# A change to a kernel

A Trainium2 kernel in raw Bass. Each change is traced through the code before it is run; then its result is given, and at the end why.

## The inputs

From the reference program:

~~~python
D_MODEL = 2048
BATCH = 1
SEQ = 128
DEPTH = 1
DEC_BATCH = 1
DEC_SEQ = 256
PAST_LEN = 128
GRID_W = 64
HEAD_DIM = 128
D_MIX = D_MODEL
D_ATTN = D_MIX // 2
D_CONV = D_MIX - D_ATTN
N_HEADS = D_ATTN // HEAD_DIM
N_KV_HEADS = 2
GQA_GROUP = N_HEADS // N_KV_HEADS
D_KV = N_KV_HEADS * HEAD_DIM
CONV_WIDTH = 3
N_EXPERTS = 16
EC_CAPACITY_FACTOR = 2
D_FF_EXPERT = D_MODEL // 2
Q_BLOCK = 128
ROPE_THETA = 10000.0
RMS_EPS = 1e-6
D_IN_PROJ = D_ATTN + 2 * D_KV + 3 * D_CONV
N_MOD = 6
kernel_name = "hybrid_attn_shortconv_ec_moe_dit_step"
_drawn_inputs = setup_inputs
def setup_inputs(seed: int = 0) -> dict:
    key = jax.random.key(seed)
    ks = jax.random.split(key, 24)
    f32 = jnp.float32
    nrm = lambda k, shape, s: jax.random.normal(k, shape, f32) * s
    d_in_s = D_MODEL ** -0.5
    return {
        "x_prompt": nrm(ks[0], (BATCH, SEQ, D_MODEL), 1.0),
        "x_sample": nrm(ks[1], (DEC_BATCH, DEC_SEQ, D_MODEL), 1.0),
        "cache_k": nrm(ks[2], (DEC_BATCH, DEPTH, PAST_LEN, N_KV_HEADS, HEAD_DIM), 1.0),
        "cache_v": nrm(ks[3], (DEC_BATCH, DEPTH, PAST_LEN, N_KV_HEADS, HEAD_DIM), 1.0),
        "c": nrm(ks[4], (DEC_BATCH, D_MODEL), 1.0),
        "c_ctx": nrm(ks[5], (D_MODEL,), 1.0),
        "w_ada": nrm(ks[6], (DEPTH, D_MODEL, N_MOD * D_MODEL), 0.5 * d_in_s),
        "b_ada": nrm(ks[7], (DEPTH, N_MOD * D_MODEL), 0.02),
        "g_norm1": 1.0 + nrm(ks[8], (DEPTH, D_MODEL), 0.02),
        "w_in": nrm(ks[9], (DEPTH, D_MODEL, D_IN_PROJ), d_in_s),
        "g_q": 1.0 + nrm(ks[10], (DEPTH, HEAD_DIM), 0.02),
        "g_k": 1.0 + nrm(ks[11], (DEPTH, HEAD_DIM), 0.02),
        "conv_w": nrm(ks[12], (DEPTH, CONV_WIDTH, D_CONV), CONV_WIDTH ** -0.5),
        "g_attn_out": 1.0 + nrm(ks[13], (DEPTH, D_ATTN), 0.02),
        "g_conv_out": 1.0 + nrm(ks[14], (DEPTH, D_CONV), 0.02),
        "w_out": nrm(ks[15], (DEPTH, D_MIX, D_MODEL), D_MIX ** -0.5),
        "g_norm2": 1.0 + nrm(ks[16], (DEPTH, D_MODEL), 0.02),
        "w_router": nrm(ks[17], (DEPTH, D_MODEL, N_EXPERTS), d_in_s),
        "w_gate": nrm(ks[18], (DEPTH, N_EXPERTS, D_MODEL, D_FF_EXPERT), d_in_s),
        "w_up": nrm(ks[19], (DEPTH, N_EXPERTS, D_MODEL, D_FF_EXPERT), d_in_s),
        "w_down": nrm(ks[20], (DEPTH, N_EXPERTS, D_FF_EXPERT, D_MODEL), D_FF_EXPERT ** -0.5),
    }
def setup_inputs(seed=0):
    import zlib
    import numpy as np
    out = dict(_drawn_inputs(seed))
    spreads = {}
    factors = {'g_norm1': 2.997, 'g_q': 8.0, 'g_attn_out': 8.0, 'g_conv_out': 8.0, 'g_norm2': 8.0}
    for name, (base, spread) in spreads.items():
        noise = np.random.default_rng([zlib.crc32(name.encode()), seed]).standard_normal(out[name].shape)
        drawn = base * np.exp(spread * noise) if base else spread * noise
        out[name] = __import__('jax').numpy.asarray(drawn.astype(out[name].dtype))
    for name, factor in factors.items():
        out[name] = (out[name] * factor).astype(out[name].dtype)
    return out
~~~

## The kernel

This version passes the check below. Parts that the changes do not touch are left out, as marked.

~~~python
from contextlib import ExitStack
import numpy as np
import concourse.bass as bass
from concourse import mybir
F32 = mybir.dt.float32
F32R = mybir.dt.float32r
ALU = mybir.AluOpType
ACT = mybir.ActivationFunctionType
AX_X = mybir.AxisListType.X
P = 128
D = 2048
KC = D // P
T_CTX, T_LAT = 128, 256
T = T_CTX + T_LAT
NT = T // P
HD = 128
NH, NKV = 8, 2
# ... lines 18 to 22 left out
D_KV = NKV * HD
D_IN = D_ATTN + 2 * D_KV + 3 * D_CONV
N_MOD = 6
NE = 16
FF = D // 2
FC = FF // P
CAP_CTX, CAP_LAT = 2 * T_CTX // NE, 2 * T_LAT // NE
CAP = CAP_CTX + CAP_LAT
PAIRS = NE // 2
ES = 64
PW = 2 * ES
# ... lines 34 to 36 left out
SLOT = 4096
BLK = 512
UC = 256
UNIT = 8 * UC
RAW = 3
PARTS = 2
BANK = 512
COLS = [(0, T_CTX), (T_CTX, T)]
C_ID, C_ROPE, C_IOTA = 0, P, P + 256
C_ALL = C_IOTA + ES
V_C, V_CTX, V_G1, V_G2, V_GA, V_GC, V_TAP = 0, 16, 32, 48, 64, 72, 80
V_ALL = V_TAP + 3 * CCH
MATS = [("g", 0), ("u", 0), ("g", 1), ("d", 0), ("u", 1), ("d", 1)]
# ... lines 50 to 56 stand in the diff
          y_prompt, y_sample, state_k, state_v):
    with ExitStack() as ctx:
        def sb(name, shape):
            return ctx.enter_context(nc.sbuf_tensor(name, shape, F32))
        def sem(name):
            return ctx.enter_context(nc.semaphore(name))
        def here():
            return -(-nc.sbuf_base // 32) * 32
        ring_at = here()
        ring = sb("ring", [P, RING, SLOT])
        res = sb("res", [P, KC * T])
        hid_at = here()
        hid = sb("hid", [P, KC * T])
        mix_at = here()
        mix = sb("mix", [P, KC * T])
        def parts_at(name, n, at):
            return nc.alloc_sbuf_tensor_at(name, [P, n], F32R, offset=at)
        raw = ring[:, 0:2, :].rearrange("p s n -> p (s n)")[:, 0:RAW * UNIT]
# ... lines 75 to 86 left out
        xT = res[:, :].rearrange("p (k t) -> p k t", k=KC)
# ... lines 88 to 90 left out
        h2_rows = x_rows
        y_rows = x_rows
# ... lines 93 to 124 left out
        ada_buf = [ring[:, 7, 0:D], ring[:, 7, D:2 * D]]
        sq2, ssum2 = sq, ssum[0]
        rt = ring[:, 1, :]
# ... lines 128 to 133 left out
        ident = sb("ident", [P, P])
        iota = sb("iota", [P, ES])
        early = sb("early", [P, 32 * KC + KC * NE + P + 256])
        cond = early[:, 0:32 * KC].rearrange("p (k n) -> p k n", k=KC)
        wr = early[:, 32 * KC:32 * KC + KC * NE].rearrange("p (k e) -> p k e", k=KC)
        ones = early[:, 32 * KC + KC * NE:32 * KC + KC * NE + P]
        rope = early[:, 32 * KC + KC * NE + P:]
        give = early[:, 0:9 * ES].rearrange("p (t s) -> p t s", t=NT)
        pick = early[:, 9 * ES:15 * ES]
        vecT = sb("vecT", [P, V_ALL])
        biasT = sb("biasT", [P, N_MOD * KC])
# ... lines 145 to 152 stand in the diff
            assert moe_at[0] <= KC * T
            return hid[:, moe_at[0] - n:moe_at[0]]
        xs = moe_piece(KC * PW).rearrange("p (k s) -> p k s", k=KC)
        act = moe_piece(BANK)
        actT = moe_piece(BANK)
        y_sb = [moe_piece(2 * BANK), moe_piece(2 * BANK)]
        giveT = [moe_piece(T), moe_piece(T)]
        psum = ctx.enter_context(nc.psum_tensor("psum", [P, 8, BANK], F32))
        bank = [psum[:, i, :] for i in range(8)]
        small_in, cache_in, wr_in = sem("small_in"), sem("cache_in"), sem("wr_in")
        x_in = [sem(f"x_in{n}") for n in range(NT)]
        w_landed = [sem(f"w_landed{n}") for n in range(4)]
        w_used = sem("w_used")
        raw_landed = [sem(f"raw_landed{n}") for n in range(RAW)]
        hi_ready, lo_ready, unit_used = sem("hi_ready"), sem("lo_ready"), sem("unit_used")
        h_hi, h_parts_ready = sem("h_hi"), sem("h_parts_ready")
        normed, mix_hi = sem("normed"), sem("mix_hi")
        ada_landed = [sem("ada_landed0"), sem("ada_landed1")]
        ada_free = sem("ada_free")
        moe_landed = [sem(f"moe_landed{n}") for n in range(RING)]
        moe_used = sem("moe_used")
        set_up, vec_turned, vec_ready, cond_ready = sem("set_up"), sem("vec_turned"), sem("vec_ready"), sem("cond_ready")
        x_turned, x_out_dve, x_out_act = sem("x_turned"), sem("x_out_dve"), sem("x_out_act")
        sq_ready, sq_added, sums_done = sem("sq_ready"), sem("sq_added"), sem("sums_done")
        var_ready, std_ready = sem("var_ready"), sem("std_ready")
        gains_ready, mod_rows_out, mod_turned, mod_read = sem("gains_ready"), sem("mod_rows_out"), sem("mod_turned"), sem("mod_read")
        h_dve, h_act = sem("h_dve"), sem("h_act")
        qkv_acc, qkv_out = sem("qkv_acc"), sem("qkv_out")
        conv_acc, conv_out = sem("conv_acc"), sem("conv_out")
        qk_ready, qk_turned, qkT_ready = sem("qk_ready"), sem("qk_turned"), sem("qkT_ready")
        score_done, max_ready, exp_done, prob_ready = sem("score_done"), sem("max_ready"), sem("exp_done"), sem("prob_ready")
        prob_turned, probT_ready, o_done, o_out = sem("prob_turned"), sem("probT_ready"), sem("o_done"), sem("o_out")
        osq_ready, osq_added = sem("osq_ready"), sem("osq_added")
        csq_ready, csq_added = sem("csq_ready"), sem("csq_added")
        mix_ready = sem("mix_ready")
        out_acc, x1_ready = sem("out_acc"), sem("x1_ready")
        sq2_ready, sq2_added = sem("sq2_ready"), sem("sq2_added")
        h2n_ready, h2_act, h2_dve = sem("h2n_ready"), sem("h2_act"), sem("h2_dve")
        logits_done, logits_out, logits_turned, shifted, exp2_done, aff_ready = sem("logits_done"), sem("logits_out"), sem("logits_turned"), sem("shifted"), sem("exp2_done"), sem("aff_ready")
# ... lines 192 to 200 stand in the diff
        ada_rows = w_ada[0]
        in_rows = w_in[0].rearrange("(k p) n -> p k n", p=P)
        out_rows = w_out[0].rearrange("(k p) n -> p k n", p=P)
        gate_rows = w_gate.rearrange("a e d f -> (a e d) f")
        up_rows = w_up.rearrange("a e d f -> (a e d) f")
        down_rows = w_down.rearrange("a e f d -> (a e f) d")
        o_b = D_ATTN + 2 * D_KV
        o_c, o_u = o_b + D_CONV, o_b + 2 * D_CONV
        N_ADA1 = KC
        U_QKV = 2 * o_b // UC
        U_CONV = 2 * 3 * D_CONV // UC
        U_OUT = 2 * D // UC
# ... lines 213 to 218 stand in the diff
            def link(self, ins):
                self.n += 1
                ins.then_inc(self.s, 1)
                self.eng.wait_ge(self.s, self.base + self.n)
            def enter(self, i, per):
                self.n0, self.per, self.base = self.n, per, i * per
            def leave(self, trips):
# ... lines 226 to 229 left out
        def _(sp):
            for n in range(NT):
                src = x_prompt[0] if n == 0 else x_sample[0, (n - 1) * P:n * P, :]
                sp.dma_start(x_rows[:, n, :], src).then_inc(x_in[n], 16)
            sp.wait_ge(small_in, 16 * 11)
            for n in range(4):
                sp.dma_start(ring[:, n, :], ada_rows[n * P:(n + 1) * P, 0:SLOT]).then_inc(w_landed[n], 16)
            with sp.Fori(1, N_ADA1 // 4) as i:
                for n in range(4):
                    sp.wait_ge(w_used, 4 * i + (n - 3))
                    sp.dma_start(ring[:, n, :], ada_rows[bass.ds(i * 4 * P + n * P, P), 0:SLOT]).then_inc(w_landed[n], 16)
            def unit_load(u, src, half, col, more=0):
                if u >= RAW:
                    sp.wait_ge(lo_ready, more + (u - RAW + 1))
                elif u == RAW - 1:
                    sp.wait_ge(w_used, N_ADA1 - 2)
                elif u == 0:
                    sp.wait_ge(w_used, N_ADA1 - 3)
                sp.dma_start(raw_unit(u).rearrange("p (k n) -> p k n", n=UC), src[:, 8 * half:8 * half + 8, bass.ds(col, UC)])\
                    .then_inc(raw_landed[u % RAW], 16)
            for u in range(U_QKV):
                unit_load(u, in_rows, u % 2, u // 2 * UC)
            with sp.Fori(0, D_CONV // UC) as i:
                for j in range(6):
                    unit_load(U_QKV + j, in_rows, j % 2, i * UC + (o_u, o_c, o_b)[j // 2], 6 * i)
            for j, (b, half) in enumerate(OUT_UNITS):
                unit_load(U_QKV + U_CONV + j, out_rows, half, b * UC)
# ... lines 257 to 268 stand in the diff
                    sp.wait_ge(ada_free, 2 + 64)
                if ORDER[q] == 0:
                    sp.wait_ge(lo_ready, U_ALL)
                if ORDER[q] == 2:
                    sp.wait_ge(unit_used, U_ALL)
                if ORDER[q] == 3:
                    sp.wait_ge(sums_done, 4)
                if ORDER[q] == 1:
                    sp.wait_ge(routed, 1)
                expert_load(0, q)
            with sp.Fori(0, PAIRS - 1) as i:
                for j in range(PER_PAIR):
                    sp.wait_ge(moe_used, PER_PAIR * i + (j + 1))
                    expert_load(i + (j + RING) // PER_PAIR, (j + RING) % PER_PAIR)
            for j in range(PER_PAIR - RING):
                sp.wait_ge(moe_used, PER_PAIR * (PAIRS - 1) + j + 1)
                expert_load(PAIRS - 1, j + RING)
            for q in range(4):
                cols = slice(q * BLK, (q + 1) * BLK)
                sp.wait_ge(last_out, NT * (q + 1))
                sp.dma_start(y_prompt[0, :, cols], y_rows[:, 0, cols]).then_inc(y_stored, 16)
                sp.dma_start(y_sample[0, :, cols].rearrange("(n p) d -> p n d", p=P), y_rows[:, 1:NT, cols]).then_inc(y_stored, 16)
            sp.wait_ge(y_stored, 16 * 8)
# ... lines 292 to 302 left out
        def _(pe):
            def mm(out, lhsT, rhs, start, stop):
                return nc.tensor.matmul(out, lhsT, rhs, start=start, stop=stop, skip_group_check=True)
            pe.wait_ge(small_in, 16 * 11)
            nc.tensor.transpose(bank[1][:, 0:V_ALL], vec_rows, ident[0:V_ALL, 0:V_ALL])
            nc.tensor.transpose(bank[2][:, 0:N_MOD * KC], bias_rows, ident[0:N_MOD * KC, 0:N_MOD * KC]).then_inc(vec_turned, 1)
# ... lines 309 to 330 left out
            for k in range(N_ADA1):
# ... lines 332 to 335 left out
                if k == 4:
                    pe.wait_ge(ada_free, 2)
                    pe.wait_ge(sq_added, KC)
                    mm(bank[3][:, 0:T], ones, ssum1, True, True).then_inc(sums_done, 1)
# ... lines 340 to 357 left out
            for u in range(U_QKV):
                b, half = u // 2, u % 2
# ... lines 360 to 437 left out
            for s in range(U_CONV):
# ... lines 439 to 461 left out
                if s == 21:
                    pe.wait_ge(osq_added, 2 * NH)
                    mm(bank[3][:, 0:T], ones, ssum[0], True, True).then_inc(sums_done, 1)
            def mixed(hh, k):
                return ap[:, hh, k, :] if k < AC else cp[:, hh, k - AC, :]
            for n in range(4):
                b, half = OUT_UNITS[n]
                u = U_QKV + U_CONV + n
                pe.wait_ge(lo_ready, u + 1)
                for j in range(2):
# ... lines 472 to 478 left out
                    if n == 0 and j == 0:
                        pe.wait_ge(csq_added, CCH)
                        mm(bank[4][:, 0:T], ones, ssum[1], True, True).then_inc(sums_done, 1)
# ... lines 482 to 501 left out
            mm(bank[3][:, 0:T], ones, sq2[1], False, True).then_inc(sums_done, 1)
            pe.wait_ge(wr_in, 16)
            for k in range(KC):
# ... lines 505 to 509 left out
                last = mm(bank[4][j:j + NE, 0:T], wr[:, k, :], hT[:, k, :], k < 4, k >= KC - 4)
            last.then_inc(logits_done, 1)
            def rows_free(g):
                if g >= 4:
                    pe.wait_ge(rows_out, g - 3)
# ... lines 515 to 519 left out
            for t in range(NT):
                last = nc.tensor.transpose(bank[3][:, t * P:(t + 1) * P], lg_parts[:, t * P:(t + 1) * P], ident[:, :])
            last.then_inc(logits_turned, 1)
            turn_groups(range(1, 8), rows_src, rows_banks, rows_turned, rows_free)
            pe.wait_ge(aff_ready, 1)
            for t in range(NT):
                last = nc.tensor.transpose(bank[3][0:NE, t * P:(t + 1) * P], lg[:, t, :], ident[:, :])
            last.then_inc(aff_turned, 1)
            turn_groups(range(8, 12), rows_src, rows_banks, rows_turned, rows_free)
            pe.wait_ge(rank_ready, 1)
# ... lines 530 to 621 stand in the diff
            a = act_e
            ch = Chain(a, act_chain)
            def copy(out, in_):
                return nc.scalar.activation(out, in_, ACT.Copy)
            a.dma_start(ident[:, :], consts[:, C_ID:C_ID + P]).then_inc(small_in, 16)
            a.dma_start(rope, consts[:, C_ROPE:C_ROPE + 256]).then_inc(small_in, 16)
            a.dma_start(iota[:, :], consts[:, C_IOTA:C_IOTA + ES]).then_inc(small_in, 16)
            for src, row, n in ((c, V_C, 16), (c_ctx.rearrange("(a d) -> a d", a=1), V_CTX, 16), (g_norm1, V_G1, 16),
                                (g_norm2, V_G2, 16), (g_attn_out, V_GA, AC), (g_conv_out, V_GC, CCH)):
                a.dma_start(vec_rows[row:row + n, :], src[0].rearrange("(k p) -> k p", p=P)).then_inc(small_in, 16)
# ... lines 632 to 635 left out
            nc.scalar.activation(cond[:, :, 0], vecT[:, V_CTX:V_CTX + KC], ACT.Silu)
            nc.scalar.activation(cond[:, :, 1], vecT[:, V_C:V_C + KC], ACT.Silu).then_inc(cond_ready, 1)
            for g in range(1, 12, 2):
                a.wait_ge(x_turned, g + 1)
                t, kk = g // 4, g % 4 * 4
# ... lines 641 to 644 left out
            for k in range(KC):
                if k >= 2:
                    a.wait_ge(sq_added, k - 1)
                nc.scalar.activation(sq1[k % 2], xT[:, k, :], ACT.Square).then_inc(sq_ready, 1)
# ... lines 649 to 654 left out
            def hi_part(u):
# ... lines 656 to 658 left out
                copy(w_part(u, 0), raw_unit(u)).then_inc(hi_ready, 1)
# ... lines 660 to 662 left out
            for k in range(1, KC, 2):
# ... lines 664 to 668 left out
                copy(hp[:, 0, k - 1, :], xhatT[:, k - 1, :]).then_inc(h_hi, 1)
                a.wait_ge(h_act, k // 2 + 1)
                copy(hp[:, 0, k, :], xhatT[:, k, :]).then_inc(h_hi, 1)
# ... lines 672 to 678 left out
            for u in range(U_QKV):
# ... lines 680 to 683 left out
                if u % 2:
                    b = u // 2
                    for t in range(NT):
# ... lines 687 to 690 left out
                        dst = kv_rows[:, t, (b - 4) * UC:(b - 3) * UC] if b >= 4 else q_rows[:, t, b * UC:(b + 1) * UC]
                        copy(dst, bank[1 + NT * (b % 2) + t][:, 0:UC]).then_inc(qkv_out, 1)
# ... lines 693 to 697 left out
            for s in range(U_CONV + 1):
# ... lines 699 to 736 left out
                if 0 <= n < 2 * NH:
                    lo, hi = COLS[0 if n < NH else 1]
# ... lines 739 to 741 left out
                    nc.scalar.activation(sq[0][:, lo:hi], mixT[:, n % NH, lo:hi], ACT.Square).then_inc(osq_ready, 1)
# ... lines 743 to 745 left out
                if s == 22:
                    root(ssum[0])
                    a.wait_ge(state_out, 32)
                    for k in range(AC):
                        a.wait_ge(normed, k + 1)
                        copy(ap[:, 0, k, :], mixT[:, k, :]).then_inc(mix_hi, 1)
            root(ssum[1])
            for k in range(CCH):
# ... lines 754 to 756 left out
                copy(cp[:, 0, k, :], mixT[:, AC + k, :]).then_inc(mix_hi, 1)
                if k == 1:
                    hi_part(U_QKV + U_CONV + 2)
            def sq2_chunk(c):
# ... lines 761 to 763 left out
                nc.scalar.activation(sq2[c % 2], xT[:, c, :], ACT.Square).then_inc(sq2_ready, 1)
# ... lines 765 to 771 left out
            for k in range(KC):
                if k % 3 < 2:
                    a.wait_ge(h2n_ready, k + 1)
                    for n, (lo, hi) in enumerate(COLS):
                        last = nc.scalar.activation(hT[:, k, lo:hi], hT[:, k, lo:hi], ACT.Identity,
                                                    scale=gain[:, 1, k, n:n + 1], bias=mod3[:, 3 * KC + k, n:n + 1])
                    last.then_inc(h2_act, 1)
            a.wait_ge(shifted, 1)
            nc.scalar.activation(lg, lg, ACT.Exp).then_inc(exp2_done, 1)
            rows_banks = [bank[5], bank[6], bank[7], bank[1]]
            for g in range(12):
                a.wait_ge(rows_turned, g + 1)
                kk = g % 4 * BLK
                copy(h2_rows[:, g // 4, kk:kk + BLK], rows_banks[g % 4][:, :]).then_inc(rows_out, 1)
            def xs_copy(i):
# ... lines 787 to 815 stand in the diff
            tt, ts, stt = nc.vector.tensor_tensor, nc.vector.tensor_scalar, nc.vector.scalar_tensor_tensor
            copy = nc.vector.tensor_copy
            v.wait_ge(vec_turned, 1)
            copy(vecT[:, :], bank[1][:, 0:V_ALL])
            copy(biasT[:, :], bank[2][:, 0:N_MOD * KC]).then_inc(vec_ready, 1)
            for g in range(0, 12, 2):
                v.wait_ge(x_turned, g + 1)
                t, kk = g // 4, g % 4 * 4
                copy(xT[:, kk:kk + 4, t * P:(t + 1) * P], bank[4 + g % 4][:, :].rearrange("p (j t) -> p j t", j=4))\
                    .then_inc(x_out_dve, 1)
            for k in range(KC):
                v.wait_ge(sq_ready, k + 1)
                if k == 0:
                    copy(ssum1, sq1[0]).then_inc(sq_added, 1)
                else:
                    v.wait_ge(sq_added, k)
                    tt(ssum1, ssum1, sq1[k % 2], ALU.add).then_inc(sq_added, 1)
            roots = [0]
            def invert_root(out, sums, n):
                roots[0] += 1
                ts(out, sums, 1.0 / n, EPS, ALU.mult, ALU.add).then_inc(var_ready, 1)
# ... lines 837 to 844 left out
            def lo_part(u):
                v.wait_ge(hi_ready, u + 1)
                tt(w_part(u, 1), raw_unit(u), w_part(u, 0).bitcast(F32), ALU.subtract).then_inc(lo_ready, 1)
            def mod_out(m):
                v.wait_ge(mod_turned, m + 1)
                src = bank[2 + m if m < 2 else 0][:, :].rearrange("p (c j n) -> p j c n", c=4, j=4)
# ... lines 851 to 855 left out
            def gains(which, scale_m, row):
                stt(gain[:, which, :, :], mod3[:, scale_m * KC:(scale_m + 1) * KC, :], 1.0,
                    vecT[:, row:row + KC].unsqueeze(2).to_broadcast([P, KC, 2]), ALU.add, ALU.mult).then_inc(gains_ready, 1)
                v.wait_ge(gains_ready, which + 1)
            v.wait_ge(w_used, N_ADA1)
            for m in range(2):
                copy(mod_rows[m], bank[m][:, :]).then_inc(mod_rows_out, 1)
# ... lines 863 to 870 left out
            for k in range(0, KC, 2):
                if k + 2 < KC:
                    h_even(k + 2)
                for kk in (k, k + 1):
                    v.wait_ge(h_hi, kk + 1)
                    tt(hp[:, 1, kk, :], xhatT[:, kk, :], hp[:, 0, kk, :].bitcast(F32), ALU.subtract).then_inc(h_parts_ready, 1)
# ... lines 877 to 880 left out
            def prep(b):
                src, g0 = (q_rows[:, :, b * UC:(b + 1) * UC], 0) if b < 4 else (kv_rows[:, :, 0:D_KV], HD)
                rows = src.rearrange("p t (h d) -> p t h d", d=HD)
# ... lines 884 to 910 left out
            def after_events(lo, hi):
                for n in range(lo, min(hi, 4 * (KC + 1))):
                    m, k = 2 + n // (KC + 1), n % (KC + 1)
                    if k == KC - 1:
                        v.wait_ge(ada_free, 2 + KC * (m - 1))
                        copy(mod_rows[0], bank[0][:, :]).then_inc(mod_rows_out, 1)
# ... lines 917 to 935 left out
            def conv_chunk(b, j):
                src = bank[1 + j][:, 0:T]
# ... lines 938 to 941 left out
                if b % 3 == 0:
                    copy(cu[:, j, :], src).then_inc(conv_out, 1)
                elif b % 3 == 1:
                    v.wait_ge(conv_out, 2 * b + j - 1)
                    tt(cu[:, j, :], src, cu[:, j, :], ALU.mult).then_inc(conv_out, 1)
                else:
                    m = b // 3 * 2 + j
                    tt(mixT[:, AC + m, :], src, cv, ALU.mult).then_inc(conv_out, 1)
                    if j == 0:
                        taps(m + 1)
            def csq_add(m):
                v.wait_ge(csq_ready, m + 1)
                if m == 0:
                    copy(ssum[1], sq[1]).then_inc(csq_added, 1)
                else:
                    v.wait_ge(csq_added, m)
                    tt(ssum[1], ssum[1], sq[1], ALU.add).then_inc(csq_added, 1)
            def mix_lo(k):
                v.wait_ge(mix_hi, k + 1)
                parts, n = (ap, k) if k < AC else (cp, k - AC)
                tt(parts[:, 1, n, :], mixT[:, k, :], parts[:, 0, n, :].bitcast(F32), ALU.subtract).then_inc(mix_ready, 1)
            for s in range(U_CONV + 1):
# ... lines 964 to 970 left out
                if 0 <= n < 2 * NH:
# ... lines 972 to 976 left out
                    ts(stat[:, 12:12 + tiles], stat[:, 10:10 + tiles], -SCALE, None, ALU.mult).then_inc(max_ready, 1)
# ... lines 978 to 987 left out
                if 0 <= n < 2 * NH:
                    lo, hi = COLS[0 if n < NH else 1]
                    v.wait_ge(o_done, n + 1)
                    copy(mixT[:, n % NH, lo:hi], bank[7][:, 0:hi - lo]).then_inc(o_out, 1)
                    v.wait_ge(osq_ready, n + 1)
                    if n % NH == 0:
                        copy(ssum[0][:, lo:hi], sq[0][:, lo:hi]).then_inc(osq_added, 1)
                    else:
                        v.wait_ge(osq_added, n)
                        tt(ssum[0][:, lo:hi], ssum[0][:, lo:hi], sq[0][:, lo:hi], ALU.add).then_inc(osq_added, 1)
# ... lines 998 to 1025 left out
            def x1_chunk(c):
# ... lines 1027 to 1030 left out
                src = bank[FIRST_BANKS[c] if c < 4 else 1 + c % 2]
# ... lines 1032 to 1035 left out
            def sq2_add(c):
# ... lines 1037 to 1039 left out
                tt(ssum2, ssum2, sq2[c % 2], ALU.add).then_inc(sq2_added, 1)
# ... lines 1041 to 1055 left out
            invert_root(rstd2, bank[3][:, 0:T], D)
            v.wait_ge(x1_ready, KC)
            for k in range(KC):
                tt(hT[:, k, :], xT[:, k, :], rstd2, ALU.mult).then_inc(h2n_ready, 1)
                if k % 3 == 0 and k:
                    kk = k - 1
                    v.wait_ge(h2n_ready, k)
                    for n, (lo, hi) in enumerate(COLS):
                        last = ts(hT[:, kk, lo:hi], hT[:, kk, lo:hi], gain[:, 1, kk, n:n + 1], mod3[:, 3 * KC + kk, n:n + 1],
                                  ALU.mult, ALU.add)
                    last.then_inc(h2_dve, 1)
            v.wait_ge(logits_done, 1)
            copy(lg_parts, bank[4][:, 0:T]).then_inc(logits_out, 1)
            v.wait_ge(logits_turned, 1)
            parts = bank[3][:, 0:T].rearrange("p (t j e) -> p t e j", t=NT, j=4)
            ch.link(nc.vector.tensor_reduce(lg, parts[:, :, 0:NE, :], AX_X, ALU.add))
            ch.link(nc.vector.tensor_reduce(r_small[:, 0:3], lg, AX_X, ALU.max))
            tt(lg, lg, r_small[:, 0:3].unsqueeze(2).to_broadcast([P, NT, NE]), ALU.subtract).then_inc(shifted, 1)
            v.wait_ge(exp2_done, 1)
# ... lines 1075 to 1082 stand in the diff
            ch.link(copy(by_pair(affP), lg.rearrange("p t (i e) -> p t i e", e=2)))
            v.wait_ge(aff_turned, 1)
            copy(affT, bank[3][0:NE, 0:T])
            ch.link(copy(work, bank[3][0:NE, 0:T]))
            for cap, (lo, hi) in ((CAP_CTX, COLS[0]), (CAP_LAT, COLS[1])):
                for _ in range(cap // 8):
                    ch.link(nc.vector.max(top8, work[:, lo:hi]))
                    ch.link(nc.vector.match_replace(work[:, lo:hi], top8, work[:, lo:hi], -1.0))
            ch.link(ts(mask, work, 0.0, None, ALU.is_lt))
            for first, (lo, hi) in ((0.0, COLS[0]), (float(CAP_CTX), COLS[1])):
                last = nc.vector.tensor_tensor_scan(rank[:, lo:hi], mask[:, lo:hi], affT[:, lo:hi], first, ALU.add, ALU.bypass)
            ch.link(last)
            ch.link(tt(rank, rank, mask, ALU.mult))
            ts(rank, rank, -1.0, None, ALU.add).then_inc(rank_ready, 1)
            v.wait_ge(rank_turned, 1)
            copy(by_pair(slotP), bank[4][:, 0:NT * NE].rearrange("p (t i e) -> p t i e", t=NT, e=2)).then_inc(routed, 1)
            def make(i):
                six = [P, 6, ES]
                pick3 = pick.rearrange("p (a s) -> p a s", a=6)
                tt(pick3, slotP[:, bass.ds(6 * i, 6)].unsqueeze(2).to_broadcast(six),
                   iota[:, :].unsqueeze(1).to_broadcast(six), ALU.is_equal).then_inc(pick_ready, 1)
                v.wait_ge(pick_ready, i + 1)
                aff = affP[:, bass.ds(6 * i, 6)].rearrange("p (t e) -> p t e", e=2)
                by_tile = pick.rearrange("p (t e s) -> p t e s", t=NT, e=2)
                tt(give[:, :, 0:2 * ES].rearrange("p t (e s) -> p t e s", e=2), by_tile,
                   aff.unsqueeze(3).to_broadcast([P, NT, 2, ES]), ALU.mult)
                last = tt(give[:, :, 2 * ES:], by_tile[:, :, 0, :], aff[:, :, 0:1].to_broadcast([P, NT, ES]), ALU.mult)
                last.then_inc(give_ready, 1)
            def xs_copy(i):
# ... lines 1112 to 1147 stand in the diff
    half = HD // 2
    inv = (np.float32(10000.0) ** (-np.arange(0, half, 2, dtype=np.float32) / np.float32(half))).astype(np.float32)
    pos = np.arange(T_LAT)
    ang = np.concatenate([(pos // GRID_W).astype(np.float32)[:, None] * inv,
                          (pos % GRID_W).astype(np.float32)[:, None] * inv], axis=1)
    for n in range(T_LAT // P):
        rows = ang[n * P:(n + 1) * P]
        o = C_ROPE + n * P
        out[:, o:o + 64] = np.cos(rows)
        out[:, o + 64:o + 128] = np.sin(rows)
    out[:, C_IOTA:] = np.arange(ES, dtype=np.float32)
# ... lines 1159 to 1161 left out
_OUTS = [(1, T_CTX, D), (1, T_LAT, D), (1, 1, T_CTX, NKV, HD), (1, 1, T_CTX, NKV, HD)]
# ... lines 1163 to 1176 left out
~~~

## The check

Each version is built for the chip and then run in the instruction-level simulator with its race detector on. The run must end, and the outputs must be finite and agree with the reference within bounds. A version can fail by a data race, a semaphore race, a deadlock, NaN or inf, wrong values, a read of memory that it has not written, or a refusal by the build. The simulator fills memory that was never written with NaN and refuses most reads of bytes that still belong to an earlier tile.

## Change 1, to the kernel above

~~~diff
--- before.py
+++ after.py
@@ -50,7 +50,7 @@
 PER_PAIR = 4 * len(MATS)
 RING = 8
 FIRST_BANKS = [1, 2, 5, 6]
-FREE = 1
+LAST_BANKS = [2, 3, 0, 1]
 ORDER = [4, 5, 6, 7, 0, 2, 3, 1]
 def build(nc, x_prompt, x_sample, cache_k, cache_v, c, c_ctx, w_ada, b_ada, g_norm1, w_in, g_q, g_k, conv_w,
           g_attn_out, g_conv_out, w_out, g_norm2, w_router, w_gate, w_up, w_down, consts,
@@ -145,8 +145,8 @@
         mod3 = sb("mod", [P, N_MOD * KC, 2])
         gain = sb("gain", [P, 2, KC, 2])
         stat = sb("stat", [P, 32])
-        slotP = sb("slotP", [P, 6 * PAIRS + 6])
-        affP = sb("affP", [P, 6 * PAIRS + 6])
+        slotP = sb("slotP", [P, 6 * PAIRS])
+        affP = sb("affP", [P, 6 * PAIRS])
         moe_at = [0]
         def moe_piece(n):
             moe_at[0] += n
@@ -192,9 +192,9 @@
         aff_turned, rank_ready, rank_turned, routed = sem("aff_turned"), sem("rank_ready"), sem("rank_turned"), sem("routed")
         rows_turned, rows_out = sem("rows_turned"), sem("rows_out")
         pick_ready, gathered, xs_dve, xs_act = sem("pick_ready"), sem("gathered"), sem("xs_dve"), sem("xs_act")
-        give_ready, blank, give_turned, giveT_ready = sem("give_ready"), sem("blank"), sem("give_turned"), sem("giveT_ready")
+        give_ready, give_turned, giveT_ready = sem("give_ready"), sem("give_turned"), sem("giveT_ready")
         sil_ready, act_ready, act_turned, actT_ready = sem("sil_ready"), sem("act_ready"), sem("act_turned"), sem("actT_ready")
-        y_out, sent, added = sem("y_out"), sem("sent"), sem("added")
+        y_out, y_last, sent, added = sem("y_out"), sem("y_last"), sem("sent"), sem("added")
         last_turned, last_out = sem("last_turned"), sem("last_out")
         dve_chain, act_chain = sem("dve_chain"), sem("act_chain")
         state_out, y_stored = sem("state_out"), sem("y_stored")
@@ -213,6 +213,8 @@
         U_ALL = U_QKV + U_CONV + U_OUT
         OUT_UNITS = [(0, 0), (1, 0), (0, 1), (1, 1)] + [(b, half) for b in range(2, U_OUT // 2) for half in range(2)]
         DRAINED = [[], [], [0], [1, 2], [3]] + [[s - 1] for s in range(5, U_OUT + 1)]
+        def chunks_of(q):
+            return range(4 * q, 4 * q + 4)
         class Chain:
             def __init__(self, eng, s):
                 self.eng, self.s, self.n, self.base = eng, s, 0, 0
@@ -257,12 +259,15 @@
             def expert_load(pair, q):
                 what, e = MATS[q // 4]
                 part, slot = q % 4, ORDER[q % RING]
+                dst = ring[:, slot, :]
                 if what == "d":
-                    rows = down_rows[bass.ds(pair * 2 * FF + e * FF + part * 256, 256), :]
+                    src = down_rows[bass.ds(pair * 2 * FF + e * FF, FF), part * BLK:(part + 1) * BLK].rearrange("(k p) n -> p k n", p=P)
+                    dst = dst.rearrange("p (k n) -> p k n", n=BLK)
                 else:
-                    rows = (gate_rows if what == "g" else up_rows)[bass.ds(pair * 2 * D + e * D + part * 512, 512), :]
-                sp.dma_start(ring[:, slot, :].rearrange("p (k n) -> p k n", k=2 if what == "d" else 4),
-                             rows.rearrange("(k p) n -> p k n", p=P)).then_inc(moe_landed[slot], 16)
+                    src = (gate_rows if what == "g" else up_rows)[bass.ds(pair * 2 * D + e * D + part * 512, 512), :]\
+                        .rearrange("(k p) n -> p k n", p=P)
+                    dst = dst.rearrange("p (k n) -> p k n", k=4)
+                sp.dma_start(dst, src).then_inc(moe_landed[slot], 16)
             sp.wait_ge(unit_used, U_QKV + U_CONV)
             for q in range(RING):
                 if ORDER[q] == 7:
@@ -530,92 +535,115 @@
             for t in range(NT):
                 last = nc.tensor.transpose(bank[4][:, t * NE:(t + 1) * NE], rank[:, t * P:(t + 1) * P], ident[0:NE, 0:NE])
             last.then_inc(rank_turned, 1)
+            def gather_quarter(q):
+                for kk in range(4):
+                    k = 4 * q + kk
+                    for t in range(NT):
+                        last = mm(bank[4 + q][:, kk * PW:(kk + 1) * PW], h2_rows[:, t, k * P:(k + 1) * P],
+                                  pick[:, t * PW:(t + 1) * PW], t == 0, t == NT - 1)
+                last.then_inc(gathered, 1)
             def gather(i):
                 pe.wait_ge(pick_ready, i + 1)
                 for q in range(4):
-                    for kk in range(4):
-                        k = 4 * q + kk
-                        for t in range(NT):
-                            last = mm(bank[4 + q][:, kk * PW:(kk + 1) * PW], h2_rows[:, t, k * P:(k + 1) * P],
-                                      pick[:, t * PW:(t + 1) * PW], t == 0, t == NT - 1)
-                    last.then_inc(gathered, 1)
-            def send(i, lo=0, hi=KC):
-                for k in range(lo, hi):
-                    if k >= 4:
-                        pe.wait_ge(added, 16 * i + (k - 3))
-                    mm(bank[4 + k % 4][:, 0:T], y_sb[k // 8][:, k % 8 * P:(k % 8 + 1) * P], giveT[k // 8], True, True)\
-                        .then_inc(sent, 1)
-            pe.wait_ge(rows_out, 12)
-            gather(0)
-            pe.wait_ge(blank, 1)
-            with pe.Fori(0, PAIRS) as i:
+                    gather_quarter(q)
+            def send_chunk(k, b):
+                n, o = k // 2 % 2, k // 4 * UC + k % 2 * P
+                mm(bank[b][:, 0:T], y_sb[n][:, o:o + P], giveT[n], True, True).then_inc(sent, 1)
+            def up_or_gate(slot, what, e, part):
+                for kk in range(4):
+                    k = 4 * part + kk
+                    for half in range(2):
+                        off = kk * FF + half * BLK
+                        last = mm(bank[0 if what == "g" else 1][ES * half:ES * half + ES, :],
+                                  xs[:, k, e * ES:(e + 1) * ES], ring[:, slot, off:off + BLK], k == 0, k == KC - 1)
+                return last
+            def down(slot, e, part, out):
+                for f in range(FC):
+                    rows = actT[:, (f % 4) * P + (f // 4) * ES:(f % 4) * P + (f // 4 + 1) * ES]
+                    for half in range(2):
+                        off = (2 * f + half) * UC
+                        row = ES * (half ^ e)
+                        last = mm(out[row:row + ES, :], rows, ring[:, slot, off:off + UC], f == 0, f == FC - 1)
+                return last
+            def turn_act(i, e):
+                pe.wait_ge(act_ready, 2 * i + (e + 1))
+                for j in range(4):
+                    last = nc.tensor.transpose(bank[4][:, j * P:(j + 1) * P], act[:, j * P:(j + 1) * P], ident[:, :])
+                last.then_inc(act_turned, 1)
+                pe.wait_ge(giveT_ready, 2 * i + 2)
+                pe.wait_ge(actT_ready, 2 * i + (e + 1))
+            def landed(i, q):
+                pe.wait_ge(moe_landed[ORDER[q % RING]], 48 * i + 16 * (q // RING + 1))
+            def round_of(i, first=False, last_pair=False):
                 for q in range(PER_PAIR):
                     what, e = MATS[q // 4]
                     part, slot = q % 4, ORDER[q % RING]
+                    start = first and e == 0
                     if part == 0 and what == "g":
-                        if e == 0:
+                        if e == 0 and not first:
                             pe.wait_ge(xs_dve, 2 * i + 2)
                             pe.wait_ge(xs_act, 2 * i + 2)
-                        pe.wait_ge(sil_ready, 2 * i + (e + FREE))
-                    if part == 0 and what == "u":
-                        pe.wait_ge(act_ready, 2 * i + (e + FREE))
+                        if not start:
+                            pe.wait_ge(sil_ready, 2 * i + e)
+                    if first and q < 4:
+                        for quarter in ([0, 1], [2], [3], [])[q]:
+                            gather_quarter(quarter)
+                        pe.wait_ge(xs_dve if q % 2 else xs_act, q // 2 + 1)
+                    if part == 0 and what == "u" and not start:
+                        pe.wait_ge(act_ready, 2 * i + e)
                     if part == 0 and what == "d":
-                        if e == 1:
+                        if e == 1 and not last_pair:
                             gather(i + 1)
                             pe.wait_ge(xs_act, 2 * i + 3)
-                        pe.wait_ge(added, 16 * i + 16)
-                        pe.wait_ge(act_ready, 2 * i + (e + 1 + FREE))
-                        for j in range(4):
-                            last = nc.tensor.transpose(bank[4][:, j * P:(j + 1) * P], act[:, j * P:(j + 1) * P], ident[:, :])
-                        last.then_inc(act_turned, 1)
-                        pe.wait_ge(y_out, 2 * i + (e + FREE))
-                        pe.wait_ge(giveT_ready, 2 * i + 2)
-                        pe.wait_ge(actT_ready, 2 * i + (e + 1))
-                    pe.wait_ge(moe_landed[slot], 48 * i + 16 * (q // RING + 1))
-                    if what == "d":
-                        for ff in range(2):
-                            f = 2 * part + ff
-                            rows = actT[:, (f % 4) * P + (f // 4) * ES:(f % 4) * P + (f // 4 + 1) * ES]
-                            for lower in range(2):
-                                for half in range(2):
-                                    off = ff * D + half * 2 * BLK + lower * BLK
-                                    row = ES * (half ^ e)
-                                    last = mm(bank[2 + lower][row:row + ES, :], rows,
-                                              ring[:, slot, off:off + BLK], f == 0, f == FC - 1)
+                        if not first:
+                            pe.wait_ge(added, 16 * i)
+                        if not start:
+                            pe.wait_ge(y_out, 2 * i + e)
+                        turn_act(i, e)
+                    landed(i, q)
+                    if what != "d":
+                        last = up_or_gate(slot, what, e, part)
+                    elif last_pair and e == 1:
+                        last = down(slot, e, part, bank[LAST_BANKS[part]][:, 0:UC])
                     else:
-                        for kk in range(4):
-                            k = 4 * part + kk
-                            for half in range(2):
-                                off = kk * FF + half * BLK
-                                last = mm(bank[0 if what == "g" else 1][ES * half:ES * half + ES, :],
-                                          xs[:, k, e * ES:(e + 1) * ES], ring[:, slot, off:off + BLK], k == 0, k == KC - 1)
+                        last = down(slot, e, part, bank[2 + part // 2][:, part % 2 * UC:(part % 2 + 1) * UC])
                     last.then_inc(moe_used, 1)
                     if q == 7:
-                        pe.wait_ge(y_out, 2 * i + FREE)
-                        send(i)
+                        if not first:
+                            pe.wait_ge(y_out, 2 * i)
+                            for k in range(KC):
+                                if k >= 4:
+                                    pe.wait_ge(added, 16 * i + (k - 19))
+                                send_chunk(k, 4 + k % 4)
                         pe.wait_ge(give_ready, i + 1)
-                        for e in range(2):
+                        for n in range(2):
                             for t in range(NT):
-                                last = nc.tensor.transpose(bank[2 + e][:, t * P:(t + 1) * P], give[:, t, e * ES:e * ES + P], ident[:, :])
+                                last = nc.tensor.transpose(bank[2 + n][:, t * P:(t + 1) * P], give[:, t, n * ES:n * ES + P], ident[:, :])
                             last.then_inc(give_turned, 1)
-            pe.wait_ge(xs_dve, 2 * PAIRS + 2)
-            pe.wait_ge(xs_act, 2 * PAIRS + 2)
-            pe.wait_ge(y_out, 2 * PAIRS + FREE)
+                    if last_pair and q >= PER_PAIR - 4:
+                        if part:
+                            turn_result(part - 1)
+                        send_last(part)
+            def send_last(q):
+                pe.wait_ge(y_last, q + 1)
+                if q == 0:
+                    pe.wait_ge(y_out, 2 * PAIRS - 1)
+                for k, b in zip(chunks_of(q), [4, 5, 6, 7] if q == 0 else [7, 4, 5, 6]):
+                    if q and b < 7:
+                        pe.wait_ge(last_out, NT * (q - 1) + b - 3)
+                    send_chunk(k, b)
             def turn_result(q):
-                pe.wait_ge(added, 16 * PAIRS + 4 * (q + 1))
+                pe.wait_ge(added, 16 * (PAIRS - 1) + 4 * (q + 1))
                 for t in range(NT):
-                    g = NT * q + t
-                    if g >= 4:
-                        pe.wait_ge(last_out, g - 3)
-                    for j in range(4):
-                        last = nc.tensor.transpose(bank[g % 4][:, j * P:(j + 1) * P], xT[:, 4 * q + j, t * P:(t + 1) * P], ident[:, :])
+                    for j, k in enumerate(chunks_of(q)):
+                        last = nc.tensor.transpose(bank[4 + t][:, j * P:(j + 1) * P], xT[:, k, t * P:(t + 1) * P], ident[:, :])
                     last.then_inc(last_turned, 1)
-            send(PAIRS, 0, 8)
-            turn_result(0)
-            send(PAIRS, 8, 12)
-            turn_result(1)
-            send(PAIRS, 12, 16)
-            turn_result(2)
+            pe.wait_ge(rows_out, 12)
+            pe.wait_ge(pick_ready, 1)
+            round_of(0, first=True)
+            with pe.Fori(1, PAIRS - 1) as i:
+                round_of(i)
+            round_of(PAIRS - 1, last_pair=True)
             turn_result(3)
         @block.scalar
         def _(act_e):
@@ -787,29 +815,45 @@
                 for q in (0, 2):
                     a.wait_ge(gathered, 4 * i + (q + 1))
                     copy(xs[:, 4 * q:4 * q + 4, :], bank[4 + q][:, :].rearrange("p (k s) -> p k s", k=4)).then_inc(xs_act, 1)
-            xs_copy(0)
-            with a.Fori(0, PAIRS) as i:
-                def silu(e):
-                    a.wait_ge(moe_used, PER_PAIR * i + (4 + 8 * e))
-                    a.wait_ge(act_turned, 2 * i + (e + FREE))
-                    nc.scalar.activation(act, bank[0][:, :], ACT.Silu).then_inc(sil_ready, 1)
-                def rows_copy(e):
-                    a.wait_ge(moe_used, PER_PAIR * i + (16 + 8 * e))
-                    for half in range(2):
-                        row = ES * (half ^ e)
-                        last = copy(y_sb[half][row:row + ES, :].rearrange("p (b n) -> p b n", b=2), psum[row:row + ES, 2:4, :])
-                    last.then_inc(y_out, 1)
-                silu(0)
+            def silu(i, e, first):
+                a.wait_ge(moe_used, PER_PAIR * i + (4 + 8 * e))
+                if not (first and e == 0):
+                    a.wait_ge(act_turned, 2 * i + e)
+                nc.scalar.activation(act, bank[0][:, :], ACT.Silu).then_inc(sil_ready, 1)
+            def rows_copy(i, e):
+                a.wait_ge(moe_used, PER_PAIR * i + (16 + 8 * e))
+                for half in range(2):
+                    row = ES * (half ^ e)
+                    last = copy(y_sb[half][row:row + ES, :].rearrange("p (b n) -> p b n", b=2), psum[row:row + ES, 2:4, :])
+                last.then_inc(y_out, 1)
+            def round_of(i, first=False, last_pair=False):
+                silu(i, 0, first)
                 for e in range(2):
                     a.wait_ge(give_turned, 2 * i + (e + 1))
                     copy(giveT[e], bank[2 + e][:, 0:T]).then_inc(giveT_ready, 1)
-                silu(1)
-                rows_copy(0)
-                xs_copy(i + 1)
-                rows_copy(1)
-            for g in range(12):
-                a.wait_ge(last_turned, g + 1)
-                copy(y_rows[:, g % NT, g // NT * BLK:(g // NT + 1) * BLK], bank[g % 4][:, :]).then_inc(last_out, 1)
+                silu(i, 1, first)
+                rows_copy(i, 0)
+                if not last_pair:
+                    xs_copy(i + 1)
+                    rows_copy(i, 1)
+            def result_out(q):
+                for t in range(NT):
+                    a.wait_ge(last_turned, NT * q + t + 1)
+                    copy(y_rows[:, t, q * BLK:(q + 1) * BLK], bank[4 + t][:, :]).then_inc(last_out, 1)
+            xs_copy(0)
+            round_of(0, first=True)
+            with a.Fori(1, PAIRS - 1) as i:
+                round_of(i)
+            round_of(PAIRS - 1, last_pair=True)
+            for q in range(4):
+                a.wait_ge(moe_used, PER_PAIR * PAIRS - 3 + q)
+                for half in range(2):
+                    row = ES * (half ^ 1)
+                    last = copy(y_sb[half][row:row + ES, q * UC:(q + 1) * UC], bank[LAST_BANKS[q]][row:row + ES, 0:UC])
+                last.then_inc(y_last, 1)
+                if q:
+                    result_out(q - 1)
+            result_out(3)
         @block.vector
         def _(v):
             ch = Chain(v, dve_chain)
@@ -1075,8 +1119,6 @@
             ch.link(nc.vector.tensor_reduce(r_small[:, 3:6], lg, AX_X, ALU.add))
             ch.link(nc.vector.reciprocal(r_small[:, 6:9], r_small[:, 3:6]))
             tt(lg, lg, r_small[:, 6:9].unsqueeze(2).to_broadcast([P, NT, NE]), ALU.mult).then_inc(aff_ready, 1)
-            nc.vector.memset(affP[:, 6 * PAIRS:], 0.0)
-            nc.vector.memset(slotP[:, 6 * PAIRS:], -1.0)
             v.wait_ge(aff_ready, 1)
             def by_pair(ap):
                 return ap[:, 0:6 * PAIRS].rearrange("p (i t e) -> p t i e", t=NT, e=2)
@@ -1112,36 +1154,39 @@
                 for q in (1, 3):
                     v.wait_ge(gathered, 4 * i + (q + 1))
                     copy(xs[:, 4 * q:4 * q + 4, :], bank[4 + q][:, :].rearrange("p (k s) -> p k s", k=4)).then_inc(xs_dve, 1)
-            def add(i):
-                for k in range(KC):
-                    v.wait_ge(sent, 16 * i + (k + 1))
-                    for n, (lo, hi) in enumerate(COLS):
-                        last = stt(xT[:, k, lo:hi], bank[4 + k % 4][:, lo:hi], mod3[:, 5 * KC + k, n:n + 1],
-                                   xT[:, k, lo:hi], ALU.mult, ALU.add)
-                    last.then_inc(added, 1)
-            v.wait_ge(routed, 1)
-            v.wait_ge(rows_out, 12)
-            make(0)
-            nc.vector.memset(y_sb[0], 0.0).then_inc(act_ready, 1)
-            nc.vector.memset(y_sb[1], 0.0).then_inc(y_out, 1)
-            nc.vector.memset(giveT[0], 0.0).then_inc(sil_ready, 1)
-            nc.vector.memset(actT, 0.0).then_inc(act_turned, 1)
-            nc.vector.memset(giveT[1], 0.0).then_inc(blank, 1)
-            xs_copy(0)
-            with v.Fori(0, PAIRS) as i:
+            def add(k, b):
+                for n, (lo, hi) in enumerate(COLS):
+                    last = stt(xT[:, k, lo:hi], bank[b][:, lo:hi], mod3[:, 5 * KC + k, n:n + 1], xT[:, k, lo:hi],
+                               ALU.mult, ALU.add)
+                last.then_inc(added, 1)
+            def round_of(i, first=False, last_pair=False):
                 for e in range(2):
-                    v.wait_ge(sil_ready, 2 * i + (e + 1 + FREE))
+                    v.wait_ge(sil_ready, 2 * i + (e + 1))
                     v.wait_ge(moe_used, PER_PAIR * i + (8 if e == 0 else 20))
                     tt(act, bank[1][:, :], act, ALU.mult).then_inc(act_ready, 1)
                     if e == 0:
-                        add(i)
-                        v.wait_ge(give_turned, 2 * i + 2)
-                        make(i + 1)
-                    else:
+                        if not first:
+                            for k in range(KC):
+                                v.wait_ge(sent, 16 * i + (k - 15))
+                                add(k, 4 + k % 4)
+                        if not last_pair:
+                            v.wait_ge(give_turned, 2 * i + 2)
+                            make(i + 1)
+                    elif not last_pair:
                         xs_copy(i + 1)
-                    v.wait_ge(act_turned, 2 * i + (e + 1 + FREE))
+                    v.wait_ge(act_turned, 2 * i + (e + 1))
                     copy(actT, bank[4][:, :]).then_inc(actT_ready, 1)
-            add(PAIRS)
+            v.wait_ge(rows_out, 12)
+            make(0)
+            xs_copy(0)
+            round_of(0, first=True)
+            with v.Fori(1, PAIRS - 1) as i:
+                round_of(i)
+            round_of(PAIRS - 1, last_pair=True)
+            for q in range(4):
+                for n, (k, b) in enumerate(zip(chunks_of(q), [4, 5, 6, 7] if q == 0 else [7, 4, 5, 6])):
+                    v.wait_ge(sent, 16 * (PAIRS - 1) + 4 * q + n + 1)
+                    add(k, b)
 def constants():
     out = np.zeros((P, C_ALL), np.float32)
     out[:, C_ID:C_ID + P] = np.eye(P, dtype=np.float32)
~~~

### Trace

1. Hunks in order.
- `FREE` goes and `LAST_BANKS = [2, 3, 0, 1]` comes.
- `slotP` and `affP` shrink to 48 columns.
- Semaphore `blank` goes and `y_last` comes.
- `chunks_of` is added.
- `expert_load` reads `w_down` by column blocks, which changes the ring slot layout.
- PE: pair 0 and pair 7 are peeled from the Fori. The first gather is interleaved, sends use a new chunk map, the tail uses banks 0-7, and `y_last`, `last_out`, `added` and `sent` counts change.
- ACT: peeled rounds, new `y_last` copies, and `result_out` from banks 4-6.
- DVE: the pad memsets of `affP` and `slotP` go. The memsets of `y_sb`, `giveT` and `actT` go, with their increments. `v.wait_ge(routed, 1)` goes. Rounds are peeled and the last adds are spread.

2. Table sizes. `make(i)` reads `bass.ds(6 * i, 6)`. The largest call is `make(i + 1)` with i = 6, columns 42 to 47 of 48. The pad is no longer read, so its memsets are not missed.

3. Down weights. The source has 1024 rows by 512 columns, seen as `[128, 8, 512]`, which is 4096 elements and fills a slot. `off = (2 * f + half) * UC` picks row chunk f and 256 columns. Part and half give D column part*512 + half*256. `rows_copy` leaves that in `y_sb[half]` at part*256. `send_chunk` for k = 7 takes n = 1, o = 256 + 128 = 384, which is D column 512 + 256 + 128 = 896 = 7*128. For k = 0 it takes n = 0, o = 0. The map agrees.

4. PSUM groups in `down`. Parts 0 and 1 share bank 2 and both start with f == 0. The Trainium skill's PSUM page says such a start clears the written bits of bank and quadrants but not the data. Part 0 has ended by then. The two halves inside a part sit in rows 0-63 and 64-127, different quadrants. No sum is lost.

5. First pair, xs. q = 0 issues quarters 0 and 1, then waits `xs_act` 1, the copy of quarter 0. q = 1 issues quarter 2 and waits `xs_dve` 1. q = 2 issues quarter 3 and waits `xs_act` 2. q = 3 waits `xs_dve` 2. Each part reads only the quarter waited for.

6. Counts without the FREE offset. With i = 0, e = 0 the waits on `sil_ready`, `act_ready` and `y_out` are skipped and nothing precedes them. With e = 1, `sil_ready` 1, `act_ready` 1 and `y_out` 1 mark the e = 0 events. ACT `silu(0, 1)` needs `moe_used` 12 and `act_turned` 1. For i = 3, `silu(3, 0)` needs `moe_used` 76 and `act_turned` 6; six turns happened in pairs 0-2.

7. Does anything read memory whose memset is gone? Pair 0 skips the send. `rows_copy` e = 0 writes `y_sb[0]` rows 0-63 and `y_sb[1]` rows 64-127, and e = 1 writes the others. Both `giveT` tiles are written in pair 0. Thus the send of pair 1 reads written bytes. `actT` is written before `actT_ready`.

8. Sends inside the loop. At i = 1, k = 4 waits `added` 1 and DVE adds k = 0 after `sent` 1. At k = 15, `added` 12. At i = 7, k = 15 waits `added` 108 and the pair ends at 112. `turn_act` waits `added` 16*i before bank 4 is reused. At e = 1, `gather(i + 1)` writes bank 4 after `actT_ready` 2i + 1, and `turn_act` follows `xs_act` 2i + 3. These are ordered.

9. The tail. Pair 7, e = 1 writes bank 2 at q = 20 after `y_out` 15, which covers `rows_copy(7, 0)` of banks 2 and 3. Banks 0 and 1 were last read by silu and by the product, and `act_ready` 16 covers both. ACT waits `moe_used` 189, 190, 191, 192, and q = 20 brings 189. `send_last(0)` waits `y_last` 1 and uses banks 4-7, with bank 4 freed by `actT_ready` 16. `turn_result(0)` waits `added` 116, then writes banks 4, 5, 6. `send_last(1)` uses 7, then 4, 5, 6 after `last_out` 1, 2, 3. `turn_result(1)` waits `added` 120. ACT makes `y_last` 2 before `result_out(0)`, while PE waits for `y_last` 2 after turning result 0, so no cycle forms.

10. The start of the DVE expert part. What stood behind the removed `v.wait_ge(routed, 1)`? The producer is `copy(by_pair(slotP), bank[4][:, 0:NT * NE]...).then_inc(routed, 1)`, on DVE. The consumer is now reached through `v.wait_ge(rows_out, 12)` and `make(0)`, whose first instruction is `tt(pick3, slotP[:, bass.ds(6 * i, 6)]..., ALU.is_equal)`. It reads `slotP` columns 0-5, which that copy writes. No DVE engine instruction lies between them, only a wait.

11. Does `rows_out` 12 stand in for `routed` 1? `rows_out` is incremented by ACT after `rows_turned`. Its twelfth comes from `turn_groups(range(8, 12), ...)`, which PE issues before `pe.wait_ge(rank_ready, 1)`. The rank transposes and the `slotP` copy come later. So `rows_out` can be 12 before the copy even starts, and it carries no knowledge of its completion. The remaining waiter on `routed` is SP, for slot 1, and nothing from SP returns to DVE before `make(0)`.

12. Might the DVE queue itself order the pair? The Trainium skill's VectorE page says the drain does not make a same-engine read-after-write safe, and that a semaphore is needed; stale reads were measured without one. The kernel's habit matches: `v.wait_ge(aff_ready, 1)` follows its own `lg` write, `v.wait_ge(pick_ready, i + 1)` follows `pick`, and `ch.link` waits after each dependent step. `affP` is covered by its `ch.link`; `slotP` alone has lost its wait. The write and the read of `slotP` are unordered.

13. Is this met on every schedule? Both instructions sit in straight-line DVE code and no alternative wait exists on any path. The missing edge is therefore static, and it comes before any expert matmul. The later `v.wait_ge(pick_ready, i + 1)` comes after the read and does not repair it.

14. Weighing. The loop counts, banks, layouts and tail close on their printed lines. The one open access is `make(0)` reading `slotP` right behind the copy that writes it, with `routed` no longer waited for by DVE. The race detector should report a read-after-write data race there, ahead of any value comparison. The remaining doubt is whether the detector treats consecutive DVE instructions as ordered, which the kernel's many self-waits speak against.

Verdict before the run: it fails with a data race (chance of passing: 6 in 100).

### Result

The version failed with a data race.

~~~text
RaceCondition: Single-core race (core 0)
READ(slotP) without proper synchronization with prior op WRITE(slotP) which is DVE instruction #553, but this READ is only synchronized with DVE instructions through #552.
Prior Instruction I-7172 : DVE TensorCopy wait:S[rank_turned]>=1 out=[dt.float32@slotP_set:[[48, 128], [2, 3], [6, 8], [1, 2]]] in=[dt.float32@psum_set+2048:[[4096, 128], [1, 48]]]  update:S[routed]++1
Current Instruction I-7174 : DVE TensorTensor wait:S[rows_out]>=12 out=[dt.float32@early_set+576:[[1152, 128], [1, 384]]] in=[dt.float32@slotP_set:[[48, 128], [1, 6], [0, 64]], dt.float32@iota_set:[[64, 128], [0, 6], [1, 64]]] op=AluOpType.is_equal  update:S[pick_ready]++1
~~~

## Trying a fix

Steps 10 to 12 found this fault: the message's `DVE TensorCopy`, `DVE instruction #553`, is the `slotP` copy that increments `routed`; the `TensorTensor` reading `slotP` is the `ALU.is_equal` of `make(0)`, which waits only for `rows_out` 12. A DVE wait for `routed` 1 has to return before it.

~~~diff
--- before.py
+++ after.py
@@ -1177,4 +1177,5 @@
                     v.wait_ge(act_turned, 2 * i + (e + 1))
                     copy(actT, bank[4][:, :]).then_inc(actT_ready, 1)
+            v.wait_ge(routed, 1)
             v.wait_ge(rows_out, 12)
             make(0)
~~~

The copy itself increments `routed` once, so waiting for 1 orders the write of `slotP` before the read in `make(0)`; later rounds inherit that order. No deadlock arises, since the copy needs only `rank_turned`. `affP` already has its `ch.link`. The risk is a fault the race hid in the peeled rounds or the tail, where banks 4 to 7 and the counts of `added`, `sent` and `last_out` seem to close. Chance of passing: 88 in 100.

The patched version passed the check.

The run confirms that a DVE wait for `routed` 1 before `make(0)` removes the race, and that no fault hidden behind it shows in the peeled rounds or the tail; the patched version was not run on a chip. The patch cures the fault and adds no more order than the read of `slotP` needs. It keeps the rest of change 1 and gives up only the dropped wait.

## Why change 1 failed

The deciding rule is in the Trainium skill's VectorE page: the drain after each DVE op does not make a same-engine read after a write safe, so such a pair needs a wait or an explicit drain between. Before the change, `v.wait_ge(routed, 1)` supplied that order.

A chip gives no guarantee here either: the page reports measured stale reads between consecutive DVE instructions with no semaphore. Of the 48 elements, the copy writes the third tile's entries for pair 0 as numbers 33 and 34, about two thirds of the way through; the read reaches those two columns only at its elements 257 and 321, so whether this pair of instructions would read stale data is not shown. A stale slot could gather wrong tokens, or none, for the first pair. This kernel on a chip: not run.

The trace in hindsight. The forecast was right. Step 10 decided it by asking which write stood behind the removed wait. Step 11 showed that `rows_out` 12 is no substitute, and step 12 brought the same-engine rule. These three steps hold. The recount gives 116 and 120 for `added` in the tail, 189 to 192 for `moe_used`, and 108 and 112 in the last pair.

Step 11 leans on the body of `turn_groups`, which is left out; the message agrees with its conclusion. The result settles the doubt in step 14: the detector does not order consecutive DVE instructions. The pass of the patched version agrees with steps 2 to 9 in the simulator only.

To carry over. When a rewritten prologue drops a wait, find the instruction that raises that semaphore and check that another remaining wait covers its completion before the first access that relies on it, even when both instructions are on VectorE.
